# A change to a kernel

A Trainium2 kernel in Tile. Each change is traced through the code before it is run; then its result is given, and at the end why.

## The inputs

From the reference program:

~~~python
D_MODEL = 1024
BATCH = 1
SEQ = 2048
DEPTH = 1
DEC_BATCH = 1
DEC_SEQ = 256
PAST_LEN = 128
HEAD_DIM = D_MODEL // 16
N_HEADS = 8
N_KV_HEADS = 2
GQA_GROUP = N_HEADS // N_KV_HEADS
WINDOW = 128
BLOCK = 128
N_FOURIER_GROUPS = 4
FOURIER_GROUP_WIDTH = D_MODEL // 16
N_MEM = 256
N_MEM_HEADS = 4
ATTN_WIDTH = N_HEADS * HEAD_DIM
KV_WIDTH = N_KV_HEADS * HEAD_DIM
FOURIER_WIDTH = N_FOURIER_GROUPS * FOURIER_GROUP_WIDTH
MEM_WIDTH = N_MEM_HEADS * HEAD_DIM
MIX_WIDTH = ATTN_WIDTH + FOURIER_WIDTH + MEM_WIDTH
IN_WIDTH = ATTN_WIDTH + 2 * KV_WIDTH + FOURIER_WIDTH + MEM_WIDTH
D_FF = 4 * D_MODEL
EPS = 1e-6
NEG_INF = -1e30
kernel_name = "hymba_style_window_gqa_fnet_memory_encoder"
_drawn_inputs = setup_inputs
def setup_inputs(seed: int = 0) -> dict:
    key = jax.random.key(seed)
    ks = jax.random.split(key, 16)
    f32 = jnp.float32
    def gain(k, shape):
        return 1.0 + 0.02 * jax.random.normal(k, shape, f32)
    return {
        'x_prompt': jax.random.normal(ks[0], (BATCH, SEQ, D_MODEL), f32),
        'x_sample': jax.random.normal(ks[1], (DEC_BATCH, DEC_SEQ, D_MODEL), f32),
        'mem_prompt': jax.random.normal(ks[2], (BATCH, N_MEM, D_MODEL), f32),
        'mem_sample': jax.random.normal(ks[3], (DEC_BATCH, N_MEM, D_MODEL), f32),
        'g_mix': gain(ks[4], (DEPTH, D_MODEL)),
        'w_in': jax.random.normal(ks[5], (DEPTH, D_MODEL, IN_WIDTH), f32) * D_MODEL ** -0.5,
        'g_mem': gain(ks[6], (DEPTH, D_MODEL)),
        'w_mem_kv': jax.random.normal(ks[7], (DEPTH, D_MODEL, 2 * MEM_WIDTH), f32) * D_MODEL ** -0.5,
        'sinks': 0.5 * jax.random.normal(ks[8], (DEPTH, N_HEADS), f32),
        'g_grp': gain(ks[9], (DEPTH, MIX_WIDTH)),
        'w_out': jax.random.normal(ks[10], (DEPTH, MIX_WIDTH, D_MODEL), f32) * MIX_WIDTH ** -0.5,
        'g_ffn': gain(ks[11], (DEPTH, D_MODEL)),
        'w_ff1': jax.random.normal(ks[12], (DEPTH, D_MODEL, D_FF), f32) * D_MODEL ** -0.5,
        'w_ff2': jax.random.normal(ks[13], (DEPTH, D_FF, D_MODEL), f32) * D_FF ** -0.5,
        'g_final': gain(ks[14], (D_MODEL,)),
    }
def setup_inputs(seed=0):
    import zlib
    import numpy as np
    out = dict(_drawn_inputs(seed))
    spreads = {}
    factors = {'g_mix': 2.911,
     'g_mem': 4.924,
     'sinks': 36.392,
     'g_grp': 3.672,
     'g_ffn': 3.72,
     'g_final': 8.228}
    for name, (base, spread) in spreads.items():
        noise = np.random.default_rng([zlib.crc32(name.encode()), seed]).standard_normal(out[name].shape)
        drawn = base * np.exp(spread * noise) if base else spread * noise
        out[name] = __import__('jax').numpy.asarray(drawn.astype(out[name].dtype))
    for name, factor in factors.items():
        out[name] = (out[name] * factor).astype(out[name].dtype)
    return out
~~~

## The kernel

This version passes the check below. Parts that the changes do not touch are left out, as marked.

~~~python
from contextlib import ExitStack
import numpy as np
import concourse.bass as bass
import concourse.tile as tile
from concourse import mybir
from concourse._compat import with_exitstack
F32 = mybir.dt.float32
F32R = mybir.dt.float32r
BF16 = mybir.dt.bfloat16
AF = mybir.ActivationFunctionType
ALU = mybir.AluOpType
AX = mybir.AxisListType
PSUM = bass.MemoryType.PSUM
DRAM = bass.MemoryType.DRAM
P = 128
D = 1024
KT = D // P
S0, S1 = 2048, 256
T = S0 + S1
NB0, NB1 = S0 // P, S1 // P
NBLK = NB0 + NB1
NH, NMH, HD = 8, 4, 64
NQ = NH + NMH
INW = 1280
FF = 4096
NF = FF // P
EPS = 1e-6
BIG = 1e30
CH = 768
NCH = T // CH
CT = CH // P
C1, C2, C3 = (float(np.cos(np.pi / 8)), float(np.sqrt(0.5)), float(np.sin(np.pi / 8)))
def _split(a):
    a = np.ascontiguousarray(a, dtype=np.float32)
    u = a.view(np.uint32).astype(np.uint64)
    u = (u + 0x7FF + ((u >> 12) & 1)) & 0xFFFFF000
    h = u.astype(np.uint32).view(np.float32)
    return h, (a - h).astype(np.float32)
def _tables():
    ident = np.eye(P, dtype=np.float32)
    a = np.arange(P)
    c = np.arange(3 * P)
    dist = np.abs(c[None, :] - P - a[:, None]).astype(np.float32)
    slopes = np.exp2(-np.arange(1, NH + 1, dtype=np.float32))
    bias = np.where(dist[:, None, :] <= P, slopes[None, :, None] * dist[:, None, :], np.float32(BIG))
    bias = np.ascontiguousarray(bias.astype(np.float32))
    ch = np.arange(HD)
# ... lines 48 to 55 left out
    seq = np.zeros((11, P, 2, P))
    s2 = np.arange(P)[:, None]
    t2 = np.arange(P)[None, :]
    for i in range(11):
        if i < 9:
# ... lines 61 to 70 left out
def _channel_order():
    lo, mid, hi = [], [], []
    for m in range(2):
        for g in range(2):
            b = (2 * m + g) * HD
            lo += [b + d for d in range(1, 32)]
            hi += [b + HD - d for d in range(1, 32)]
        b = 2 * m * HD
        mid += [b, b + HD, b + 32, b + HD + 32]
    return np.array(lo + mid + hi)
@with_exitstack
def trunk(ctx, tc, x, mem, w_in, w_mem, w_out, w1, w2, g_mix, g_mem, g_grp, g_ffn,
          g_final, sinks, ident_d, bias_d, cdft_d, seq_d, y):
    nc = tc.nc
    pe, act, dve, pool, sp = nc.tensor, nc.scalar, nc.vector, nc.gpsimd, nc.sync
    def mm(out, lhsT, rhs, start, stop):
        pe.matmul(out, lhsT, rhs, start=start, stop=stop)
    def hi_of(out, src, scale=1.0):
        act.activation(out, src, AF.Copy, scale=scale)
    def lo_of(out, src, hi, eng=None):
        (eng or dve).tensor_tensor(out=out, in0=src, in1=hi.bitcast(F32), op=ALU.subtract)
    cpool = ctx.enter_context(tc.tile_pool(name="consts", bufs=1))
    dpool = ctx.enter_context(tc.tile_pool(name="scratch", bufs=1, space=DRAM))
    ident = cpool.tile([P, P], F32, name="ident")
    sp.dma_start(ident, ident_d)
    mhalf = cpool.tile([P, 4], F32, name="mhalf")
    dve.memset(mhalf, -0.5)
    Qd = dpool.tile([NBLK, P, NQ, P], F32R, name="Qd")
    Kd = dpool.tile([P, 2, 2, T], F32R, name="Kd")
    Vd = dpool.tile([NBLK, P, 2, 2, HD], F32R, name="Vd")
    Kmd = dpool.tile([2, P, NMH, 2, 2 * P], F32R, name="Kmd")
    Vmd = dpool.tile([2, P, 2, NMH, 2, HD], F32R, name="Vmd")
    Yd0 = dpool.tile([S0, 2 * P], F32, name="Yd0")
    Yd1 = dpool.tile([S1, 2 * P], F32, name="Yd1")
    X2d = dpool.tile([T, D], F32, name="X2d")
    def rstd_of(st, width):
        pool.tensor_scalar(out=st, in0=st, scalar1=1.0 / width, scalar2=EPS, op0=ALU.mult, op1=ALU.add)
        pool.tensor_tensor(out=st, in0=st, in1=mhalf[:, 0:st.shape[1]], op=ALU.pow)
    def region(stack, side, name, bufs=1, space=None):
        kw = {} if space is None else {"space": space}
        return stack.enter_context(tc.tile_pool(name=name, bufs=bufs, side=side, reuse_waits="tile", **kw))
    left, right = ExitStack(), ExitStack()
    if True:
# ... lines 114 to 118 left out
        cdft = apool.tile([P, 2, P], F32R, name="cdft")
        def stage4k(name):
            return apool.tile([P, D], F32, tag="x", bufs=4, name=name)
        def norm(xs, gbc, name):
            for i, xt in enumerate(xs):
                jk = apool.tile([P, D], BF16, tag="Ks", bufs=1, name=f"jk_{name}_{i}")
                st = apool.tile([P, 1], F32, tag="st", bufs=4, name=f"st_{name}_{i}")
                act.activation(jk, xt, AF.Square, accum_out=st)
                rstd_of(st, D)
                dve.scalar_tensor_tensor(out=xt, in0=xt, scalar=st, in1=gbc, op0=ALU.mult, op1=ALU.mult)
        def transposed(xs, name):
            hh, hl = [], []
            for kp in range(KT // 2):
                ps = pst.tile([P, 2, 2, P], F32, tag="t", name=f"tp_{name}_{kp}")
                for j in range(2):
                    for i in range(2):
                        k = 2 * kp + j
                        pe.transpose(ps[:, j, i, :], xs[i][:, k * P:(k + 1) * P], ident)
                h = apool.tile([P, 2, 2, P], F32R, tag="hT", bufs=11, name=f"hh_{name}_{kp}")
                l = apool.tile([P, 2, 2, P], F32R, tag="hT", bufs=11, name=f"hl_{name}_{kp}")
                hi_of(h, ps)
                lo_of(l, ps, h)
                for j in range(2):
                    hh.append(h[:, j].rearrange("p b t -> p (b t)"))
                    hl.append(l[:, j].rearrange("p b t -> p (b t)"))
            return hh, hl
        def proj_T(ps, wh, wl, hh, hl):
            for k in range(KT):
                mm(ps, wh(k), hh[k], k == 0, False)
                mm(ps, wh(k), hl[k], False, False)
                mm(ps, wl(k), hh[k], False, k == KT - 1)
        def proj_N(ps, wh, wl, hh, hl, i):
            t = slice(i * P, (i + 1) * P)
            for k in range(KT):
                mm(ps, hh[k][:, t], wh(k), k == 0, False)
                mm(ps, hh[k][:, t], wl(k), False, False)
                mm(ps, hl[k][:, t], wh(k), False, k == KT - 1)
        def loads(src, name):
            xs = []
            for i in range(2):
                xt = stage4k(f"x_{name}_{i}")
                sp.dma_start(xt, src[i * P:(i + 1) * P, :])
                xs.append(xt)
            return xs
        def stage(i, name):
            if i % 2:
                return stage4k(name)
            return apool.tile([P, D], F32, tag="Qs", bufs=2, name=name)
        mem0 = loads(mem[0:256, :], "m0")
        gmem = fpool.tile([P, D], F32, tag="F8", bufs=5, name="gmem")
        sp.dma_start(gmem, g_mem.partition_broadcast(P))
        norm(mem0, gmem, "m0")
        wm = []
        for kq in range(2):
            wm.append([fpool.tile([P, 4, 512], F32R, tag="F8", bufs=5, name=f"wm{c}_{kq}") for c in "hl"])
        for kp in range(4):
            s = stage(kp, f"wms_{kp}")
            sv = s.rearrange("p (k n) -> p k n", k=2)
            sp.dma_start(sv, w_mem[kp * 256:(kp + 1) * 256, :].rearrange("(k p) n -> p k n", p=P))
            h, l = wm[kp // 2]
            o = slice((kp % 2) * 2, (kp % 2) * 2 + 2)
            hi_of(h[:, o], sv)
            lo_of(l[:, o], sv, h[:, o])
        def wmem(c, lo, hi):
            return lambda k: wm[k // 4][c][:, k % 4, lo:hi]
        def mem_kv(r, hh, hl):
            for m in range(2):
                ps = psm.tile([P, 256], F32, tag="m", name=f"km_{r}_{m}")
                proj_T(ps, wmem(0, m * P, (m + 1) * P), wmem(1, m * P, (m + 1) * P), hh, hl)
                kt = fpool.tile([P, 2, 256], F32R, tag="Mh", bufs=2, name=f"kms_{r}_{m}")
                hi_of(kt[:, 0], ps)
                lo_of(kt[:, 1], ps, kt[:, 0])
                for dup in range(2):
                    for par in range(2):
                        sp.dma_start(Kmd[r, dup * HD:(dup + 1) * HD, 2 * m + par].bitcast(F32),
                                       kt[par * HD:(par + 1) * HD].bitcast(F32))
            for i in range(2):
                ps = psm.tile([P, 256], F32, tag="m", name=f"vm_{r}_{i}")
                proj_N(ps, wmem(0, 256, 512), wmem(1, 256, 512), hh, hl, i)
                vt = fpool.tile([P, NMH, 2, HD], F32R, tag="Ml", bufs=2, name=f"vms_{r}_{i}")
                psv = ps.rearrange("p (h d) -> p h d", h=NMH)
                hi_of(vt[:, :, 0, :], psv)
                lo_of(vt[:, :, 1, :], psv, vt[:, :, 0, :])
                sp.dma_start(Vmd[r, :, i].bitcast(F32), vt.bitcast(F32))
# ... lines 203 to 206 left out
        win = [[apool.tile([P, INW], F32R, name=f"win{c}_{k}") for c in "hl"] for k in range(KT)]
        gmix = apool.tile([P, D], F32, name="gmix")
# ... lines 209 to 229 left out
        def winc(c, lo, hi):
            return lambda k: win[k][c][:, lo:hi]
        def f8(name):
            return fpool.tile([P, 8, 2 * P], F32, tag="F8", bufs=5, name=name)
        TT = dve.tensor_tensor
        def add(o, a, b):
            TT(out=o, in0=a, in1=b, op=ALU.add)
        def sub(o, a, b):
            TT(out=o, in0=a, in1=b, op=ALU.subtract)
        X = f8("X")
        fe, fo, fab, ffg = f8("fe"), f8("fo"), f8("fab"), f8("ffg")
        def odd(j):
            sub(ffg[:, j - 1], fo[:, j], fo[:, 8 - j])
            add(ffg[:, j + 2], fo[:, j], fo[:, 8 - j])
        def quarter(j):
            add(fab[:, j:j + 2], fe[:, j:j + 2], fe[:, j + 4:j + 6])
            sub(fab[:, j + 4:j + 6], fe[:, j:j + 2], fe[:, j + 4:j + 6])
        X1 = fpool.tile([P, 2, 2 * P], F32, name="X1")
        ready = {}
        def fetch(g):
            if g < 9:
                ready[g] = x0 if g == 0 else loads(x[g * 256:(g + 1) * 256, :], f"x{g}")
        def channel_mix(g, u, xg):
            pg = psg.tile([P, 2, 2, P], F32, tag="g", name=f"pg_{g}")
# ... lines 254 to 272 left out
        def values(g, vT):
            vt = apool.tile([P, 2, 2, 2, HD], F32R, tag="Vs", bufs=1, name=f"vs_{g}")
            pv = pst.tile([P, 2, P], F32, tag="t", name=f"pv_{g}")
            for i in range(2):
                pe.transpose(pv[:, i], vT[:, i * P:(i + 1) * P], ident)
            psv = pv.rearrange("p i (v d) -> p i v d", v=2)
            hi_of(vt[:, :, :, 0], psv)
            lo_of(vt[:, :, :, 1], psv, vt[:, :, :, 0])
            sp.dma_start(Vd[2 * g:2 * g + 2].rearrange("b p v l d -> p b (v l d)").bitcast(F32),
                         vt.rearrange("p b v l d -> p b (v l d)").bitcast(F32))
        def group(g, side=None):
# ... lines 284 to 287 left out
            for mp in (3, 2, 0, 1, 4):
# ... lines 289 to 292 left out
                ps = psm.tile([P, 2, 256], F32, tag="m", name=f"pj_{g}_{mp}")
# ... lines 294 to 299 left out
                if mp == 3:
                    xg = None
                    if g >= 4:
                        xg = X1 if g == 8 else fpool.tile([P, 2, 2 * P], F32, tag="xg", bufs=1, name=f"xg_{g}")
                    u = [apool.tile([P, 2, 256], F32R, tag=f"u{c}", bufs=1, name=f"u{c}_{g}") for c in "hl"]
# ... lines 305 to 307 left out
                elif mp == 2:
                    vT = apool.tile([P, 256], F32, tag="vT", bufs=1, name=f"vT_{g}")
                    act.activation(vT, ps[:, 1], AF.Copy)
                    kt = apool.tile([P, 2, 256], F32R, tag="Ks", bufs=1, name=f"ks_{g}")
# ... lines 312 to 318 left out
                else:
                    q = apool.tile([P, 2, 2, 2, P], F32R, tag="Qs", bufs=2, name=f"q_{g}_{mp}")
# ... lines 321 to 337 left out
        ggf = fpool.tile([P, 256], F32, name="ggf")
        sp.dma_start(ggf, g_grp[512:768].partition_broadcast(P))
        def axpy(o, a, c, b, op):
            dve.scalar_tensor_tensor(out=o, in0=a, scalar=c, in1=b, op0=ALU.mult, op1=op)
        def spectrum(ti, M, full, nrev):
            seq = apool.tile([P, 2, 2, 2, P], F32R, tag="x", bufs=4, name=f"seq_{ti}")
            pool.dma_start(seq[:, 0:nrev], seq_d[ti, :, 0:nrev])
            n = 2 if full else 1
            Mh = fpool.tile([P, 2, 2, P], F32R, tag="Mh", bufs=2, name=f"Mh_{ti}")
            Ml = fpool.tile([P, 2, 2, P], F32R, tag="Ml", bufs=2, name=f"Ml_{ti}")
            hi_of(Mh[:, 0:n], M[:, 0:n])
            lo_of(Ml[:, 0:n], M[:, 0:n], Mh[:, 0:n])
            po = psg.tile([P, 2, 2, P], F32, tag="g", name=f"po_{ti}")
# ... lines 351 to 361 left out
        def spread(ti, po, nrev, outs):
            yr = fpool.tile([P, 2, 256], F32, tag="yr", bufs=2, name=f"yr_{ti}")
            qs = fpool.tile([P, 2, 2, 62], F32, tag="qs", bufs=1, name=f"qs_{ti}")
# ... lines 365 to 372 left out
            st = fpool.tile([P, 2], F32, tag="fst", bufs=2, name=f"fst_{ti}")
            for r in range(nrev):
                jk = fpool.tile([P, 256], BF16, tag="fjk", bufs=1, name=f"fjk_{ti}_{r}")
# ... lines 376 to 380 left out
        def fourier():
# ... lines 382 to 401 left out
            def cols(t):
                return t.rearrange("p (m c) -> p m c", m=2)
            YA, YB = f8("YA"), f8("YB")
            YS = fpool.tile([P, 2, 2 * P], F32, name="YS")
            def place(t1):
                if t1 > 8:
                    return [YS[:, t1 - 9]]
                rows = [t1, 16 - t1] if 0 < t1 < 8 else [t1]
                return [(YA if t < 8 else YB)[:, t % 8] for t in rows]
            A, B = slice(0, 66), slice(66, 128)
            def mtile(ti):
                return fpool.tile([P, 2, 2, P], F32, tag="M", bufs=2, name=f"M_{ti}")
            def comb(u, v, op):
                return lambda out, c, eng: eng.tensor_tensor(out=out, in0=cols(u)[:, :, c], in1=cols(v)[:, :, c], op=op)
            def lin(u, s, v, op):
                return lambda out, c, eng: axpy(out, cols(u)[:, :, c], s, cols(v)[:, :, c], op)
            def scal(u, s):
                return lambda out, c, eng: act.activation(out, cols(u)[:, :, c], AF.Copy, scale=s)
            PL, MI = ALU.add, ALU.subtract
            def pair(t1, re, ni_pos, ni_neg):
                M = mtile(t1)
                re(M[:, 0, :, A], A, dve)
                re(M[:, 1, :, B], B, pool)
                ni_pos(M[:, 0, :, B], B, pool)
                ni_neg(M[:, 1, :, A], A, dve)
                return M
            def real(ti, a0, a1, op):
                M = mtile(ti)
                TT(out=M[:, 0].rearrange("p m c -> p (m c)"), in0=a0, in1=a1, op=op)
                return M
# ... lines 432 to 444 left out
            ]
            waiting = None
            act.activation(cv, cv, AF.Copy, scale=C2)
            for ti, build in plan:
                M = build()
# ... lines 450 to 469 left out
        for _ in side:
# ... lines 471 to 473 left out
    if True:
# ... lines 475 to 480 left out
        bias = ip.tile([P, NH, 3 * P], BF16, name="bias")
        pool.dma_start(bias, bias_d)
        nsink = ip.tile([P, NH], F32, name="nsink")
        sp.dma_start(nsink, sinks.partition_broadcast(P))
        dve.tensor_scalar(out=nsink, in0=nsink, scalar1=-1.0, scalar2=0.0, op0=ALU.mult, op1=ALU.add)
        def load_pair(b0):
# ... lines 487 to 491 left out
            kk = ip.tile([P, 2, 2, 4 * P], F32R, tag="kk", bufs=2, name=f"kb_{b0}")
            sp.dma_start(kk[:, :, :, 0:nk * P].bitcast(F32), Kd[:, :, :, ka * P:kz * P].bitcast(F32))
            vv = ip.tile([P, 4, 2, 2, HD], F32R, tag="vv", bufs=2, name=f"vb_{b0}")
            pair = []
            for b in (b0, b0 + 1):
                q = ip.tile([P, NQ, P], F32R, tag="q", bufs=3, name=f"qb_{b}")
# ... lines 498 to 503 left out
                stt = ip.tile([P, 40], F32, tag="stats", bufs=4, name=f"stats_{b}")
# ... lines 505 to 507 left out
        def load_mem(r):
            km = ip.tile([P, NMH, 2, 2 * P], F32R, tag="km", bufs=1, name=f"km_{r}")
            sp.dma_start(km.bitcast(F32), Kmd[r].bitcast(F32))
            vm = ip.tile([P, 2, NMH, 2, HD], F32R, tag="vm", bufs=1, name=f"vm_{r}")
            sp.dma_start(vm.bitcast(F32), Vmd[r].bitcast(F32))
            memkv[r] = (km, vm)
        def ptile(name):
            return ip.tile([P, 512], F32, tag="p", bufs=4, name=name)
        def a_win(B, u):
            b, st, n, c0 = B["b"], B["st"], B["nk"] * P, B["c0"]
            s = ps_s.tile([P, 3 * P], F32, tag="s", name=f"s_{b}_{u}")
# ... lines 519 to 528 left out
        def a_mem(pair, h):
            b0 = pair[0]["b"]
            km, _ = memkv[pair[0]["r"]]
            s = ps_s.tile([P, 2, 256], F32, tag="s", name=f"sm_{b0}_{h}")
# ... lines 533 to 542 left out
        def b_win(B, u, p):
            b, nk = B["b"], B["nk"]
            t = ps_t.tile([P, 4, P], F32, tag="t", name=f"t_{b}_{u}")
            for j in range(nk):
                pe.transpose(t[:, j], p[:, j * P:(j + 1) * P], ident)
            if u % 4 == 0:
                B["pt", u // 4] = [bp.tile([P, 3, 4, P], F32R, tag=f"pt{c}", bufs=2, name=f"pt{c}_{b}_{u}") for c in "hl"]
            h, l = (x[:, 0:nk, u % 4] for x in B["pt", u // 4])
            hi_of(h, t[:, 0:nk])
            lo_of(l, t[:, 0:nk], h)
        def b_mem(pair, h, p):
            b0 = pair[0]["b"]
            t = ps_t.tile([P, 2, 2, P], F32, tag="t", name=f"tm_{b0}_{h}")
            for j in range(2):
                for i in range(2):
                    pe.transpose(t[:, j, i], p[:, i * 256 + j * P:i * 256 + (j + 1) * P], ident)
            mh = bp.tile([P, 2, 256], F32R, tag="pmh", bufs=2, name=f"pmh_{b0}_{h}")
            ml = bp.tile([P, 2, 256], F32R, tag="pml", bufs=2, name=f"pml_{b0}_{h}")
            tv = t.rearrange("p j i t -> p j (i t)")
            hi_of(mh, tv)
            lo_of(ml, tv, mh)
            return mh, ml
        def evac_o(po, name):
            ot = bp.tile([P, 4, P], F32, tag="ot", bufs=2, name=name)
            act.activation(ot, po, AF.Copy)
            return ot
        def combine(B, heads, srcs, name):
            st, yt = B["st"], B["y"]
            po = ps_o.tile([P, 4, 2, HD], F32, tag="o", name=name)
            for i, src in enumerate(srcs):
                pe.transpose(po[:, i].rearrange("p l d -> p (l d)"), src, ident)
            ol = bp.tile([P, 4, HD], F32, tag="ol", bufs=2, name=f"l{name}")
            act.activation(ol, po[:, :, 1], AF.Copy)
            c0 = heads * HD if heads < NH else 768
            ys = yt[:, c0:c0 + 256].rearrange("p (h d) -> p h d", d=HD)
            TT(out=ol, in0=po[:, :, 0], in1=ol, op=ALU.add)
            TT(out=ys, in0=ol, in1=st[:, 12 + heads:16 + heads].unsqueeze(2).to_broadcast([P, 4, HD]), op=ALU.mult)
        def recip(B, a, n):
            st = B["st"]
            dve.reciprocal(out=st[:, 12 + a:12 + a + n], in_=st[:, 12 + a:12 + a + n])
        def c_win(B, kv):
            b, st = B["b"], B["st"]
            h, l = B.pop(("pt", kv))
            po = ps_o.tile([P, 4, P], F32, tag="o", name=f"ot_{b}_{kv}")
            pf = po.rearrange("p h t -> p (h t)")
# ... lines 588 to 592 left out
            ot = evac_o(po, f"ots_{b}_{kv}")
            es = slice(28 + 4 * kv, 32 + 4 * kv)
            hs = slice(4 * kv, 4 * kv + 4)
            sub(st[:, es], st[:, hs], nsink[:, hs])
            act.activation(st[:, es], st[:, es], AF.Exp)
            add(st[:, 12 + 4 * kv:16 + 4 * kv], st[:, 12 + 4 * kv:16 + 4 * kv], st[:, es])
            recip(B, 4 * kv, 4)
# ... lines 600 to 602 left out
        def ytile(B):
            if "y" in B:
                return
            b = B["b"]
            B["y"] = bp.tile([P, D], F32, tag="y", bufs=3, name=f"y_{b}")
        def yload(B):
            b = B["b"]
            src = Yd1[(b - NB0) * P:(b - NB0 + 1) * P] if B["r"] else Yd0[b * P:(b + 1) * P]
            sp.dma_start(B["y"][:, 512:768], src)
        def c_mem(pair, h, mh, ml):
            b0 = pair[0]["b"]
            vm = memkv[pair[0]["r"]][1]
            if h % 2 == 0:
                pair[0]["mo"] = ps_o.tile([P, 2, 256], F32, tag="o", name=f"otm_{b0}_{h}")
# ... lines 617 to 621 left out
            if h % 2 == 1:
                pair[0].setdefault("ot", []).append(evac_o(po.rearrange("p a (b t) -> p (a b) t", b=2), f"otms_{b0}_{h}"))
            if h < 3:
                return None
            ots = pair[0]["ot"]
            def fin():
                for i, B in enumerate(pair):
                    ytile(B)
                    recip(B, NH, NMH)
                    combine(B, NH, [ots[g // 2][:, (g % 2) * 2 + i] for g in range(4)], f"om_{B['b']}")
                    normalise(B, 768, 256, 25)
            return fin
        def normalise(B, c0, w, si):
            b, st = B["b"], B["st"]
            ys = B["y"][:, c0:c0 + w]
            jk = bp.tile([P, 512], BF16, tag="ol", bufs=2, name=f"jk_{b}_{si}")
            act.activation(jk[:, 0:w], ys, AF.Square, accum_out=st[:, si:si + 1])
            rstd_of(st[:, si:si + 1], w)
            dve.scalar_tensor_tensor(out=ys, in0=ys, scalar=st[:, si:si + 1], in1=wctx["g"][:, c0:c0 + w],
                                     op0=ALU.mult, op1=ALU.mult)
        def stage_e(B):
            b = B["b"]
            B["yT"] = []
            for g in range(2):
                t = ps_t.tile([P, 4, P], F32, tag="t", name=f"ty_{b}_{g}")
                for j in range(4):
                    pe.transpose(t[:, j], B["y"][:, (4 * g + j) * P:(4 * g + j + 1) * P], ident)
                h = bp.tile([P, 4, P], F32R, tag="yth", bufs=3, name=f"yth_{b}_{g}")
                l = bp.tile([P, 4, P], F32R, tag="ytl", bufs=3, name=f"ytl_{b}_{g}")
                hi_of(h, t)
                lo_of(l, t, h)
                B["yT"].append((h, l))
        wo = []
        wctx = {}
        def open_out():
            wctx["g"] = bp.tile([P, D], F32, name="ggrp")
            sp.dma_start(wctx["g"], g_grp.partition_broadcast(P))
            for k in range(KT):
                wh = bp.tile([P, D], F32R, name=f"woh_{k}")
                wl = bp.tile([P, D], F32R, name=f"wol_{k}")
                s = bp.tile([P, D], F32, tag="xr", bufs=2, name=f"wos_{k}")
                sp.dma_start(s, w_out[k * P:(k + 1) * P, :])
                hi_of(wh, s)
                lo_of(wl, s, wh, pool if k % 2 else dve)
                wo.append((wh, wl))
        def outproj(B):
            b = B["b"]
            xt = bp.tile([P, D], F32, tag="xr", bufs=2, name=f"xr_{b}")
            sp.dma_start(xt, x[b * P:(b + 1) * P, :])
            for n in range(2):
                ps = ps_p.tile([P, 512], F32, tag="p", name=f"op_{b}_{n}")
                ns = slice(n * 512, (n + 1) * 512)
                for k in range(KT):
                    h, l = B["yT"][k // 4]
                    wh, wl = wo[k]
                    mm(ps, h[:, k % 4], wh[:, ns], k == 0, False)
                    yield
                    mm(ps, h[:, k % 4], wl[:, ns], False, False)
                    yield
                    mm(ps, l[:, k % 4], wh[:, ns], False, k == KT - 1)
                    yield
                add(xt[:, ns], xt[:, ns], ps)
            sp.dma_start(X2d[b * P:(b + 1) * P, :], xt)
        feed = []
        def drain(n):
            while n > 0 and feed:
                try:
                    next(feed[0])
                    n -= 1
                except StopIteration:
                    feed.pop(0)
        units = []
        for b0 in range(0, NBLK, 2):
# ... lines 695 to 697 left out
        NU = 2 * NH + NMH
# ... lines 699 to 701 left out
        LA, LB = 2, 3
        def at(n, f):
            later.setdefault(n, []).append(f)
        def done(B):
            normalise(B, 0, 512, 24)
        def start_out(B):
            stage_e(B)
            feed.append(outproj(B))
        n = 0
        while n < len(units) + LB or later:
            if n < len(units):
                kind, b0, i, h = units[n]
                if n % NU == (10 if n < NU else 2) and b0 + 2 < NBLK:
                    pairs[b0 + 2] = load_pair(b0 + 2)
                if kind == "m" and b0 == NB0 and h == 0:
                    load_mem(1)
                pend_a[n] = a_win(pairs[b0][i], h) if kind == "w" else a_mem(pairs[b0], h)
            m = n - LA
            if 0 <= m < len(units):
                kind, b0, i, h = units[m]
                if kind == "w":
                    b_win(pairs[b0][i], h, pend_a.pop(m))
                else:
                    pend_b[m] = b_mem(pairs[b0], h, pend_a.pop(m))
            m = n - LB
            if 0 <= m < len(units):
                kind, b0, i, h = units[m]
                if kind == "w" and h % 4 == 3:
                    B = pairs[b0][i]
# ... lines 731 to 736 left out
                if kind == "m":
                    f = c_mem(pairs[b0], h, *pend_b.pop(m))
                    if f:
                        at(n + 1, f)
                        at(n + 1, lambda B=pairs[b0][0]: yload(B))
                        at(n + 3, lambda B=pairs[b0][0]: start_out(B))
            for f in later.pop(n, []):
                f()
            if n == 0:
# ... lines 746 to 751 left out
    if True:
        lp = region(left, "left", "ffn_l")
        rp = region(right, "right", "ffn_r")
        ps_h = region(right, "right", "ps_fh", 1, PSUM)
        ps_t = region(left, "left", "ps_ft", 2, PSUM)
        ps_y = region(left, "left", "ps_fy", 2, PSUM)
        HC = CH // 2
        NJ = NF // 2
        KH = KT // 2
        gffn = lp.tile([P, D], F32, name="gffn")
        sp.dma_start(gffn, g_ffn.partition_broadcast(P))
        gfin = rp.tile([P, D], F32, name="gfin")
        sp.dma_start(gfin, g_final.partition_broadcast(P))
        def granule(name, src):
            t = lp.tile([P, 512], F32, tag="raw", bufs=10, name=name)
            if src is not None:
                sp.dma_start(t, src)
            return t
        def sums(name):
            return lp.tile([P, 5 * P], F32, tag="sum", bufs=3, name=name)
        def norm_tile(c, i):
            r0 = c * CH + i * P
            xs = [granule(f"xs{n}_{c}_{i}", X2d[r0:r0 + P, n * 512:(n + 1) * 512]) for n in range(2)]
            st = rp.tile([P, 2], F32, tag="fst", bufs=4, name=f"fs_{c}_{i}")
            for n in range(2):
                jk = rp.tile([P, 512], BF16, tag="fjk", bufs=1, name=f"fj{n}_{c}_{i}")
                act.activation(jk, xs[n], AF.Square, accum_out=st[:, n:n + 1])
            pool.tensor_tensor(out=st[:, 0:1], in0=st[:, 0:1], in1=st[:, 1:2], op=ALU.add)
            rstd_of(st[:, 0:1], D)
            for n in range(2):
                dve.scalar_tensor_tensor(out=xs[n], in0=xs[n], scalar=st[:, 0:1], in1=gffn[:, n * 512:(n + 1) * 512],
                                         op0=ALU.mult, op1=ALU.mult)
            return xs
        def build(XT, c):
            for i in range(CT // 2):
                xa = norm_tile(c, i)
                xb = norm_tile(c, i + CT // 2)
                ts_ = slice(i * P, (i + 1) * P)
                for k in range(KH):
                    t = ps_t.tile([P, 4, P], F32, tag="t", name=f"tf_{c}_{i}_{k}")
                    ks = slice(k * P, (k + 1) * P)
                    for o, xx in enumerate((xb[0], xa[1], xa[0], xb[1])):
                        pe.transpose(t[:, o], xx[:, ks], ident)
                    R = granule(f"R_{c}_{i}_{k}", None).rearrange("p (o t) -> p o t", o=4)
                    act.activation(R, t, AF.Copy)
                    S = sums(f"S_{c}_{i}_{k}").rearrange("p (o t) -> p o t", o=5)
                    pool.tensor_tensor(out=S[:, 0], in0=R[:, 2], in1=R[:, 3], op=ALU.add)
                    pool.tensor_tensor(out=S[:, 1], in0=R[:, 0], in1=R[:, 3], op=ALU.subtract)
                    pool.tensor_tensor(out=S[:, 2], in0=R[:, 1], in1=R[:, 2], op=ALU.subtract)
                    pool.tensor_tensor(out=S[:, 3:5], in0=R[:, 0:2], in1=R[:, 2:4], op=ALU.add)
                    h, l = (x[:, :, k, ts_] for x in XT)
                    hi_of(h[:, 0:2], R[:, 2:4])
                    lo_of(l[:, 0:2], R[:, 2:4], h[:, 0:2])
                    hi_of(h[:, 2:7], S)
                    lo_of(l[:, 2:7], S, h[:, 2:7])
                    yield
        def make_xt(c):
            XT = [lp.tile([P, 7, KH, HC], F32R, name=f"XT{q}_{c}", tag=f"XT{q}", bufs=1) for q in "hl"]
            return XT, build(XT, c)
        PROD = {1: ((0, 3, ALU.add), 2), 2: ((2, 3, ALU.add), 0), 3: ((0,), 3), 4: ((3,), 4),
                5: ((0, 1, ALU.add), 1), 6: ((2, 0, ALU.subtract), 5), 7: ((1, 3, ALU.subtract), 6)}
        ORDER = (1, 4, 5, 2, 3, 7, 6)
        steps = [(c, j, q) for c in range(NCH) for j in range(NJ) for q in ORDER]
        raw, summed, ops, w2t = {}, {}, {}, {}
        def w1_load(c, j):
            for a in (0, 3, 1, 2):
                raw[c, j, a] = granule(f"w1_{c}_{j}_{a}", w1[j, a])
        def w2_load(c, j):
            raw[c, j, "w2"] = [[granule(f"w2_{c}_{j}_{n}_{q}", w2[2 * j + q, :, n * 512:(n + 1) * 512])
                                for q in range(2)] for n in range(2)]
        def w2_split(c, j, n):
            out = []
            for q in range(2):
                s = raw[c, j, "w2"][n][q]
                h = rp.tile([P, 512], F32R, tag="w2h", bufs=5, name=f"w2h_{c}_{j}_{n}_{q}")
                l = rp.tile([P, 512], F32R, tag="w2l", bufs=5, name=f"w2l_{c}_{j}_{n}_{q}")
                hi_of(h, s)
                lo_of(l, s, h, pool)
                out.append((h, l))
            w2t[c, j, n] = out
        def presum(s):
            if s >= len(steps):
                return
            c, j, q = steps[s]
            if q == ORDER[0]:
                w1_load(c, j)
            a = PROD[q][0]
            if len(a) == 1:
                summed[s] = raw[c, j, a[0]]
                return
            t = sums(f"as_{c}_{j}_{q}")[:, 0:512]
            pool.tensor_tensor(out=t, in0=raw[c, j, a[0]], in1=raw[c, j, a[1]], op=a[2])
            summed[s] = t
        def presplit(s):
            if s >= len(steps):
                return
            c, j, q = steps[s]
            t = summed.pop(s)
            h = rp.tile([P, KH, P], F32R, tag="w1h", bufs=3, name=f"w1h_{c}_{j}_{q}")
            l = rp.tile([P, KH, P], F32R, tag="w1l", bufs=3, name=f"w1l_{c}_{j}_{q}")
            tv = t.rearrange("p (k m) -> p k m", k=KH)
            hi_of(h, tv)
            lo_of(l, tv, h)
            ops[s] = (h, l)
        H = {}
        def quarter(c, j, nm, r):
            dve.scalar_tensor_tensor(out=r, in0=r, scalar=0.0, in1=r, op0=ALU.max, op1=ALU.mult)
            def split():
                h = rp.tile([P, HC], F32R, tag="hh", bufs=6, name=f"hh_{c}_{j}_{nm}")
                l = rp.tile([P, HC], F32R, tag="hl", bufs=6, name=f"hl_{c}_{j}_{nm}")
                hi_of(h, r)
                lo_of(l, r, h)
                H[c, j, nm] = (h, l)
            return split
        def product(s, XT):
            c, j, q = steps[s]
            bi = PROD[q][1]
            h, l = ops.pop(s)
            ps = ps_h.tile([P, HC], F32, tag="h", bufs=4, name=f"pr_{c}_{j}_{q}")
            for k in range(KH):
                mm(ps, h[:, k], XT[0][:, bi, k], k == 0, False)
                mm(ps, h[:, k], XT[1][:, bi, k], False, False)
                mm(ps, l[:, k], XT[0][:, bi, k], False, k == KH - 1)
            return ps
        def post(s, ps, M):
            c, j, q = steps[s]
            def mt(i):
                M[i] = rp.tile([P, HC], F32, tag="m", bufs=7, name=f"m{i}_{c}_{j}")
                return M[i]
            def ptt(o, a, b, op):
                pool.tensor_tensor(out=o, in0=a, in1=b, op=op)
            if q in (1, 4, 5):
                act.activation(mt(q), ps, AF.Copy)
                if q == 5:
                    ptt(mt("d"), M[4], M[5], ALU.subtract)
                    ptt(M[1], M[1], M["d"], ALU.add)
            elif q == 2:
                add(M[4], M[4], ps)
                ptt(mt("x"), M[1], M[4], ALU.subtract)
                return [quarter(c, j, 2, M[4])]
            elif q == 3:
# ... lines 893 to 902 left out
        def slices(c, j, acc, byrow=False):
            order = [(n, i) for n in range(2) for i in range(CT)]
            if byrow:
                order.sort(key=lambda o: o[1])
            for n, i in order:
                ns = slice(n * 512, (n + 1) * 512)
                half, o = divmod(i, CT // 2)
                ts_ = slice(o * P, (o + 1) * P)
                ps = ps_y.tile([P, 512], F32, tag="y", name=f"y_{c}_{j}_{i}_{n}")
                for q in range(2):
                    hh, hl = H[c, j, 2 * q + half]
                    wh, wl = w2t[c, j, n][q]
                    mm(ps, hh[:, ts_], wh, q == 0, False)
                    mm(ps, hh[:, ts_], wl, False, False)
                    mm(ps, hl[:, ts_], wh, False, q == 1)
                add(acc[i][:, ns], acc[i][:, ns], ps)
                yield n, i
        def final(c, at, i):
            r0 = c * CH + i * P
            st = rp.tile([P, 2], F32, tag="fst", bufs=4, name=f"ff_{c}_{i}")
            for n in range(2):
                jk = rp.tile([P, 512], BF16, tag="fjk", bufs=1, name=f"fk{n}_{c}_{i}")
                act.activation(jk, at[:, n * 512:(n + 1) * 512], AF.Square, accum_out=st[:, n:n + 1])
            pool.tensor_tensor(out=st[:, 0:1], in0=st[:, 0:1], in1=st[:, 1:2], op=ALU.add)
            rstd_of(st[:, 0:1], D)
            dve.scalar_tensor_tensor(out=at, in0=at, scalar=st[:, 0:1], in1=gfin, op0=ALU.mult, op1=ALU.mult)
            act.dma_start(y[r0:r0 + P, :], at)
        XT, g = make_xt(0)
        for _ in g:
            pass
        for s in range(3):
            presum(s)
        for s in range(2):
            presplit(s)
        s = 0
        deferred = []
        finals = []
        acc = None
        for c in range(NCH):
            prev = None
            for j in range(NJ):
                B = {}
                tail = j == NJ - 1 and c + 1 < NCH
                for qi in range(7):
                    presum(s + 3)
                    presplit(s + 2)
                    if qi == 1:
                        w2_load(c, j)
                    ps = product(s, XT)
                    if not (tail and qi == 6):
                        for f in deferred:
                            f()
                        deferred = []
                    deferred += post(s, ps, B)
                    if qi == 3:
                        w2_split(c, j, 0)
                    if qi == 6 and not tail:
                        w2_split(c, j, 1)
                    if finals:
                        finals.pop(0)()
                    if j == 0 and qi == 6:
                        acc = [rp.tile([P, D], F32, tag="acc", bufs=6, name=f"acc_{c}_{i}") for i in range(CT)]
                        for i in range(CT):
                            r0 = c * CH + i * P
                            sp.dma_start(acc[i], X2d[r0:r0 + P, :])
                    if prev is not None and qi > 0 and not tail:
                        for _ in range(2):
                            next(prev)
                    s += 1
                if tail:
                    XTn, g = make_xt(c + 1)
                    for n, i in prev:
                        next(g, None)
                        if n == 1 and i == 4:
                            for f in deferred:
                                f()
                            deferred = []
                            w2_split(c, j, 1)
                    for n, i in slices(c, j, acc):
                        next(g, None)
                    for _ in g:
                        pass
                    XT = XTn
                    finals = [lambda c=c, a=acc[i], i=i: final(c, a, i) for i in range(CT)]
                else:
                    prev = slices(c, j, acc)
            if c + 1 == NCH:
                for f in deferred:
                    f()
                for n, i in slices(c, j, acc, True):
                    if n == 1:
                        final(c, acc[i], i)
        right.close()
        left.close()
def kernel(**inputs):
    import concourse.bacc as _bacc
    from concourse.bass_utils import run_bass_kernel_spmd as _run
    v = {n: np.asarray(a) for n, a in inputs.items()}
    order = _channel_order()
    rows = np.concatenate([np.arange(512), 512 + order, np.arange(768, 1024)])
    ident, bias, cdft, seq = _tables()
    feeds = [
# ... lines 1005 to 1008 left out
        ("w_out", v["w_out"][0][rows]),
        ("w1", v["w_ff1"][0].reshape(2, KT // 2, P, NF // 2, 2, P).transpose(3, 4, 0, 2, 1, 5).reshape(NF // 2, 4, P, D // 2)),
        ("w2", v["w_ff2"][0].reshape(NF, P, D)),
        ("g_mix", v["g_mix"][0]),
        ("g_mem", v["g_mem"][0]),
        ("g_grp", v["g_grp"][0][rows]),
        ("g_ffn", v["g_ffn"][0]),
        ("g_final", v["g_final"]),
        ("sinks", v["sinks"][0]),
        ("ident", ident),
        ("bias", bias),
        ("cdft", cdft),
        ("seq", seq),
# ... lines 1022 to 1024 left out
    for name, a in feeds:
        a = np.ascontiguousarray(a)
        arrays[f"in_{name}_dram"] = a
        args.append(nc.dram_tensor(f"in_{name}_dram", a.shape, mybir.dt.from_np(a.dtype), kind="ExternalInput").ap())
    out = nc.dram_tensor("out_0_dram", (T, D), F32, kind="ExternalOutput").ap()
# ... lines 1030 to 1032 left out
    got = np.asarray(r.results[0]["out_0_dram"])
    return got[:S0].reshape(1, S0, D), got[S0:].reshape(1, S1, D)
~~~

## The check

Each version is built for the chip and then run in the instruction-level simulator with its race detector on. The run must end, and the outputs must be finite and agree with the reference within bounds. A version can fail by a data race, a semaphore race, a deadlock, NaN or inf, wrong values, a read of memory that it has not written, or a refusal by the build. The simulator fills memory that was never written with NaN and refuses most reads of bytes that still belong to an earlier tile. Tile gives a tile its slot at its first write; tiles of one tag take their slots in the order in which the code first writes them, while other ready work may be reordered; a deadlock over slots is found when the kernel is built.

## Change 1, to the kernel above

~~~diff
--- before.py
+++ after.py
@@ -758,8 +758,8 @@
         HC = CH // 2
         NJ = NF // 2
         KH = KT // 2
-        gffn = lp.tile([P, D], F32, name="gffn")
-        sp.dma_start(gffn, g_ffn.partition_broadcast(P))
+        gffnT = lp.tile([P, KT], F32, name="gffnT")
+        sp.dma_start(gffnT, g_ffn)
         gfin = rp.tile([P, D], F32, name="gfin")
         sp.dma_start(gfin, g_final.partition_broadcast(P))
         def granule(name, src):
@@ -769,9 +769,10 @@
             return t
         def sums(name):
             return lp.tile([P, 5 * P], F32, tag="sum", bufs=3, name=name)
-        def norm_tile(c, i):
+        def norm_load(c, i):
             r0 = c * CH + i * P
-            xs = [granule(f"xs{n}_{c}_{i}", X2d[r0:r0 + P, n * 512:(n + 1) * 512]) for n in range(2)]
+            return [granule(f"xs{n}_{c}_{i}", X2d[r0:r0 + P, n * 512:(n + 1) * 512]) for n in range(2)]
+        def norm_tile(xs, c, i):
             st = rp.tile([P, 2], F32, tag="fst", bufs=4, name=f"fs_{c}_{i}")
             for n in range(2):
                 jk = rp.tile([P, 512], BF16, tag="fjk", bufs=1, name=f"fj{n}_{c}_{i}")
@@ -779,32 +780,54 @@
             pool.tensor_tensor(out=st[:, 0:1], in0=st[:, 0:1], in1=st[:, 1:2], op=ALU.add)
             rstd_of(st[:, 0:1], D)
             for n in range(2):
-                dve.scalar_tensor_tensor(out=xs[n], in0=xs[n], scalar=st[:, 0:1], in1=gffn[:, n * 512:(n + 1) * 512],
-                                         op0=ALU.mult, op1=ALU.mult)
-            return xs
+                act.activation(xs[n], xs[n], AF.Copy, scale=st[:, 0:1])
         def build(XT, c):
-            for i in range(CT // 2):
-                xa = norm_tile(c, i)
-                xb = norm_tile(c, i + CT // 2)
-                ts_ = slice(i * P, (i + 1) * P)
-                for k in range(KH):
+            q1, q2 = [], []
+            def push(unit):
+                if q2:
+                    i, k, S = q2.pop(0)
+                    h, l = (x[:, :, k, i * P:(i + 1) * P] for x in XT)
+                    hi_of(h[:, 2:7], S)
+                    lo_of(l[:, 2:7], S, h[:, 2:7])
+                if q1:
+                    i, k, R = q1.pop(0)
+                    S = sums(f"S_{c}_{i}_{k}").rearrange("p (o t) -> p o t", o=5)
+                    pool.tensor_tensor(out=S[:, 0], in0=R[:, 2], in1=R[:, 3], op=ALU.add)
+                    pool.tensor_tensor(out=S[:, 1], in0=R[:, 0], in1=R[:, 3], op=ALU.subtract)
+                    pool.tensor_tensor(out=S[:, 2], in0=R[:, 1], in1=R[:, 2], op=ALU.subtract)
+                    pool.tensor_tensor(out=S[:, 3:5], in0=R[:, 0:2], in1=R[:, 2:4], op=ALU.add)
+                    h, l = (x[:, :, k, i * P:(i + 1) * P] for x in XT)
+                    hi_of(h[:, 0:2], R[:, 2:4])
+                    lo_of(l[:, 0:2], R[:, 2:4], h[:, 0:2])
+                    q2.append((i, k, S))
+                if unit:
+                    i, k, xa, xb = unit
                     t = ps_t.tile([P, 4, P], F32, tag="t", name=f"tf_{c}_{i}_{k}")
                     ks = slice(k * P, (k + 1) * P)
                     for o, xx in enumerate((xb[0], xa[1], xa[0], xb[1])):
                         pe.transpose(t[:, o], xx[:, ks], ident)
                     R = granule(f"R_{c}_{i}_{k}", None).rearrange("p (o t) -> p o t", o=4)
-                    act.activation(R, t, AF.Copy)
-                    S = sums(f"S_{c}_{i}_{k}").rearrange("p (o t) -> p o t", o=5)
-                    pool.tensor_tensor(out=S[:, 0], in0=R[:, 2], in1=R[:, 3], op=ALU.add)
-                    pool.tensor_tensor(out=S[:, 1], in0=R[:, 0], in1=R[:, 3], op=ALU.subtract)
-                    pool.tensor_tensor(out=S[:, 2], in0=R[:, 1], in1=R[:, 2], op=ALU.subtract)
-                    pool.tensor_tensor(out=S[:, 3:5], in0=R[:, 0:2], in1=R[:, 2:4], op=ALU.add)
-                    h, l = (x[:, :, k, ts_] for x in XT)
-                    hi_of(h[:, 0:2], R[:, 2:4])
-                    lo_of(l[:, 0:2], R[:, 2:4], h[:, 0:2])
-                    hi_of(h[:, 2:7], S)
-                    lo_of(l[:, 2:7], S, h[:, 2:7])
+                    for o in range(2):
+                        act.activation(R[:, o::2], t[:, o::2], AF.Copy, scale=gffnT[:, o * KH + k:o * KH + k + 1])
+                    q1.append((i, k, R))
+            H2 = CT // 2
+            xl = {i: norm_load(c, i) for i in (0, H2)}
+            for i in (0, H2):
+                norm_tile(xl[i], c, i)
+                yield
+            for i in range(H2):
+                if i + 1 < H2:
+                    for o in (i + 1, i + 1 + H2):
+                        xl[o] = norm_load(c, o)
+                for k in range(KH):
+                    push((i, k, xl[i], xl[i + H2]))
+                    if i + 1 < H2 and k in (1, 2):
+                        o = i + 1 + (k - 1) * H2
+                        norm_tile(xl[o], c, o)
                     yield
+            push(None)
+            yield
+            push(None)
         def make_xt(c):
             XT = [lp.tile([P, 7, KH, HC], F32R, name=f"XT{q}_{c}", tag=f"XT{q}", bufs=1) for q in "hl"]
             return XT, build(XT, c)
@@ -833,7 +856,7 @@
             if s >= len(steps):
                 return
             c, j, q = steps[s]
-            if q == ORDER[0]:
+            if (c, j, 0) not in raw:
                 w1_load(c, j)
             a = PROD[q][0]
             if len(a) == 1:
@@ -1012,7 +1035,7 @@
         ("g_mix", v["g_mix"][0]),
         ("g_mem", v["g_mem"][0]),
         ("g_grp", v["g_grp"][0][rows]),
-        ("g_ffn", v["g_ffn"][0]),
+        ("g_ffn", v["g_ffn"][0].reshape(KT, P).T),
         ("g_final", v["g_final"]),
         ("sinks", v["sinks"][0]),
         ("ident", ident),
~~~

### Trace

1. The diff, hunk by hunk.
 - `gffn` [128,1024], filled by broadcast, becomes `gffnT` [128,8], filled by a plain DMA.
 - `norm_tile` splits. `norm_load` allocates two granules of tag `raw` (bufs=10) per row block. `norm_tile` keeps the statistics and scales in place on the scalar engine by `st`.
 - `build` becomes a software pipeline with lists `q1` (R, tag `raw`) and `q2` (S, tag `sum`, bufs=3). It loads the next pair of row blocks before the units of the current pair. The gain moves to the evacuation of `t` (PSUM tag `t`, bufs=2).
 - `presum` tests `(c, j, 0) not in raw` instead of `q == ORDER[0]`.
 - The host feeds `g_ffn` as `reshape(KT, P).T`, [128,8].

2. Is the gain applied to the right feature? `gffnT[p, m]` = g[128m + p]. The transposes fill `t[:, 0..3]` from `(xb[0], xa[1], xa[0], xb[1])[:, ks]`. Slots 0 and 2 therefore hold features 128k + p, and slots 1 and 3 hold 512 + 128k + p. `R[:, o::2]` with column `o * KH + k` uses column k for slots 0,2 and column 4+k for slots 1,3. For k=3, o=1 that is column 7, the last. The factor is per partition after the transpose, so values match.

3. Are the new operands legal? `scale=st[:, 0:1]` and `scale=gffnT[:, c:c+1]` are [128,1] fp32. The Trainium skill gives ACTIVATE a scale that may be a per-partition pointer operand, with SBUF or PSUM data. `in == out` on `xs[n]` covers the identical elements. `t[:, o::2]` stays within one 2 KiB bank (4·128·4 bytes = 2048), and Tile serialises it against the transposes. `gffnT` is written by its DMA before any read. SBUF use shrinks here.

4. Is the `presum` test equivalent? `w1_load` writes `raw[c, j, a]` for a = 0,3,1,2, and no other printed line writes such keys. The first step of each (c,j) is `ORDER[0]`, so the load still happens at that step and once. Its timing is unchanged: at `j`, qi=4, `presum(s + 3)` reaches step 0 of the next j, or of chunk c+1 when j=15.

5. Pipeline indices: `push` pops `q2`, then `q1`, then adds a unit. The twelve units are (i,k), i=0..2, k=0..3. The final `push(None)` twice drains them: the first writes S for unit 11 and finishes unit 10; the second finishes unit 11. `norm_tile` for i+1 runs after k=1 and for i+1+3 after k=2, before use. In the final call `q1` is empty and `q2` has one entry. Every XT slice gets written.

6. How many `raw` slots does the first build need (c=0, nothing else live)? `norm_load(0)`, `norm_load(3)`: 4. Then loads 1 and 4: 8. R(0,0): 9. Before R(0,1) is allocated, R(0,0) has all its readers issued (`S`, `hi_of`, `lo_of`). At i=1, blocks 0 and 3 have had their last transpose, so live are blocks 1,4 (4), R(0,3), blocks 2,5 (4): 9. It fits in 10. `S` has at most two live of 3.

7. How many at the tail of chunk 0 (j=15)? Tiles already holding `raw`:
 - At qi=4, `presum` loads w1 of (1,0): 4 granules.
 - `w2_load(0,15)` at qi=1 takes 4; `w2_split(c, j, 0)` at qi=3 lets two go. The other two wait for `w2_split(c, j, 1)`, placed at `n == 1 and i == 4`, the eleventh trip of `prev`.
 So 6 remain when `make_xt(1)` starts.
 First `next(g)`: blocks 0 and 3, 4 granules, total 10. Third `next(g)`: blocks 1 and 4 ask for 4 more, in the order xs0_1, xs1_1, xs0_4, xs1_4, and only then R(0,0).

8. Can the two w2 granules be released ahead? Their split is later in the code, but it is other work and needs no `raw` slot: it needs `w2h`/`w2l` slots, which the j=14 matmuls of `prev` release. Granting that, 8 are held and xs0_1, xs1_1 take slots 9 and 10. xs0_4 has none.

9. Can blocks 0 or 3 be released? Each granule is read by the transposes of all four k. `ps_t` has two buffers: units k=0 and k=1 can be transposed, but k=2 needs the `t` of k=0 evacuated. That evacuation writes R(0,0), whose slot comes after xs0_4 and xs1_4 in tag `raw`. So blocks 0 and 3 wait for R(0,0), and R(0,0) waits for xs0_4.

10. Can the w1 granules of (1,0) be released? By the end of qi=6 the code has issued presums for q=1 (0,3), q=4 (3) and q=5 (0,1). Remaining readers: q=2 reads 2,3; q=3 reads 0; q=7 reads 1,3; q=6 reads 2,0. Thus each granule has a reader left. q=2, q=7 and q=6 write `sums` tiles, which follow every `S_1_...` tile of the build in tag `sum`; `S_1_0_0` reads R(0,0). Granules 2 and 3 need q=2, granule 1 needs q=7, granule 0 needs q=6. None can go first.

11. Can blocks 1 go? They are read by transposes of i=1, later in tag `t` order than those of i=0, so they are stuck too. The demand is 4 (w1) + 4 (blocks 0,3) + 4 (blocks 1,4) = 12 before the first R, against 10. The former code needed 4 + 4 + one R = 9 once w2 was split, which closes.

12. Weighing: the gain layout, the operands, the list pipeline and the w1 test hold. The slot cycle xs0_4 → release of blocks 0/3 → R(0,0) → xs0_4, with the w1 granules held behind S, stands on every schedule, since tag order is fixed. It should be found when the kernel is built. The forecast is a deadlock over slots of tag `raw`.

Verdict before the run: it deadlocks (chance of passing: 4 in 100).

### Result

The version deadlocked.

~~~text
DeadlockException: Deadlock detected!
Tile acc_1_0_15118 (needed by I-15124, InstDMACopy from kernel.py::990) is waiting for a slot of tag 'acc' of pool 'ffn_r' (bufs=6); all of that tag's slots are held by acc_0_0_10068, acc_0_1_10069, acc_0_2_10070, acc_0_3_10071, acc_0_4_10072, acc_0_5_10073.
Tile tf_1_0_2_14487 (needed by I-14488, InstMatmult from kernel.py::808) is waiting for a slot of tag 't' of pool 'ps_ft' (bufs=2); all of that tag's slots are held by tf_1_0_0_14429, tf_1_0_1_14452.
Tile xs0_1_4_14425 (needed by I-14426, InstDMACopy from kernel.py::768) is waiting for a slot of tag 'raw' of pool 'ffn_l' (bufs=10); all of that tag's slots are held by w1_1_0_0_14289, w1_1_0_1_14293, w1_1_0_2_14295, w1_1_0_3_14291, xs0_1_0_14377, xs0_1_1_14421, xs0_1_3_14381, xs1_1_0_14379, xs1_1_1_14423, xs1_1_3_14383.
If the tiles on a line above must be live at the same time, raise bufs= for their tag or give some of them another tag.
  line 1053, in kernel: with tile.TileContext(nc) as tc:
~~~

## Trying a fix

Steps 7 to 11 found it: the message's ten `raw` holders are four `w1_1_0` granules, four of blocks 0/3 and `xs0_1_1`, `xs1_1_1`; `xs0_1_4` waits. With R, demand is 13. Loading `w1_1_0_2` at its first use leaves 12; `gffn`'s freed space supplies two slots.

~~~diff
--- before.py
+++ after.py
@@ -764,5 +764,5 @@
         sp.dma_start(gfin, g_final.partition_broadcast(P))
         def granule(name, src):
-            t = lp.tile([P, 512], F32, tag="raw", bufs=10, name=name)
+            t = lp.tile([P, 512], F32, tag="raw", bufs=12, name=name)
             if src is not None:
                 sp.dma_start(t, src)
@@ -837,7 +837,6 @@
         steps = [(c, j, q) for c in range(NCH) for j in range(NJ) for q in ORDER]
         raw, summed, ops, w2t = {}, {}, {}, {}
-        def w1_load(c, j):
-            for a in (0, 3, 1, 2):
-                raw[c, j, a] = granule(f"w1_{c}_{j}_{a}", w1[j, a])
+        def w1_load(c, j, a):
+            raw[c, j, a] = granule(f"w1_{c}_{j}_{a}", w1[j, a])
         def w2_load(c, j):
             raw[c, j, "w2"] = [[granule(f"w2_{c}_{j}_{n}_{q}", w2[2 * j + q, :, n * 512:(n + 1) * 512])
@@ -857,7 +856,8 @@
                 return
             c, j, q = steps[s]
-            if (c, j, 0) not in raw:
-                w1_load(c, j)
             a = PROD[q][0]
+            for o in a[:2]:
+                if (c, j, o) not in raw:
+                    w1_load(c, j, o)
             if len(a) == 1:
                 summed[s] = raw[c, j, a[0]]
~~~

Before the build, q=1, 4 and 5 load only granules 0, 3 and 1. Three, eight block granules and one R fill 12 slots; R(0,1) reuses R(0,0). At i=1 the count is again 3 + 4 + 1 + 4. Two more slots cost 4096 bytes per partition against 4064 freed by the narrower gain, so space grows by 32 bytes. The exact fit, with no spare slot, is the main risk, since a hidden holder would deadlock it again. Chance of passing: 85 in 100.

The patched version passed the check.

The run confirms the build orders and the values agree; it was not run on a chip. The patch cures the fault; by the count above, all twelve slots are in use at the peak. The cause's "supplies two slots" is 32 bytes short: 4064 freed, 4096 taken. It gives up load lead for every `j`: w1 granule 1 loads two steps later, granule 2 three, each in the `presum` that sums it. No hunk was tested alone.

## Why change 1 failed

The rule comes from the check: tiles of one tag take slots in code order, so a tile cannot wait for a release that itself needs a later slot of the same tag. The original kernel was protected because its next row blocks were loaded only after the `R` tiles of the current pair, which left a slot for each `R` once the w2 granules were split.

On a chip. The build stops while the instructions are being ordered, so no program exists and nothing reaches a chip.

The trace in hindsight. Steps 7 and 9 to 11 decided it and hold: neither the blocks nor the w1 granules can leave first. The message shows no w2 granule among the holders, which settles the assumption in step 8 that the w2 split gets through. Step 11 counts the demand before the first `R`; the try adds that `R`, and the slots have to cover the count with it: 13 against 10 slots in the change, 12 against 12 in the patched version. The `acc` wait was not foreseen, but it is downstream: the `fst` tiles that `final` writes for chunk 0 follow those of `norm_tile` for chunk 1, and `fs_1_4` cannot be written while `xs0_1_4` waits.

To carry over. When loads are hoisted ahead in a software pipeline, add up every tile of their tag that is live where that pipeline meets other users of the tag, in code order, including the next tile that must be written before anything is freed, and check whether a held tile's release needs a slot of the same tag that comes later.
